# A change to a kernel

A Trainium2 kernel in raw Bass. Each change is traced through the code before it is run; then its result is given, and at the end why.

## The inputs

From the reference program:

~~~python
D_MODEL = 4096
BATCH = 1
SEQ = 256
DEPTH = 1
MEM_LEN = 256
MIX_WIDTH = D_MODEL
DIFF_WIDTH = MIX_WIDTH // 2
FOURIER_WIDTH = MIX_WIDTH // 4
MEM_WIDTH = MIX_WIDTH - DIFF_WIDTH - FOURIER_WIDTH
DIFF_HEAD_DIM = 128
DIFF_HEADS = DIFF_WIDTH // (2 * DIFF_HEAD_DIM)
DIFF_V_DIM = 2 * DIFF_HEAD_DIM
FOURIER_GROUPS = 4
FOURIER_GROUP_DIM = FOURIER_WIDTH // FOURIER_GROUPS
MEM_HEADS = 4
MEM_HEAD_DIM = MEM_WIDTH // MEM_HEADS
Q_BLOCK = 128
RMS_EPS = 1e-6
LAMBDA_STD = 0.1
SPLIT_WIDTHS = (DIFF_WIDTH, DIFF_WIDTH, DIFF_WIDTH, DIFF_WIDTH,
                FOURIER_WIDTH, FOURIER_WIDTH,
                MEM_WIDTH, MEM_WIDTH)
IN_COLS = 4 * DIFF_WIDTH + 2 * FOURIER_WIDTH + 2 * MEM_WIDTH
kernel_name = 'hybrid_diffattn_fnet_memxattn_encoder'
_drawn_inputs = setup_inputs
def setup_inputs(seed: int = 0) -> dict:
    key = jax.random.key(seed)
    ks = jax.random.split(key, 16)
    f32 = jnp.float32
    x = jax.random.normal(ks[0], (BATCH, SEQ, D_MODEL), f32)
    mem = jax.random.normal(ks[1], (BATCH, MEM_LEN, D_MODEL), f32)
    g_in = 1.0 + 0.02 * jax.random.normal(ks[2], (DEPTH, D_MODEL), f32)
    w_in = jax.random.normal(ks[3], (DEPTH, D_MODEL, IN_COLS), f32) * D_MODEL ** -0.5
    g_mem = 1.0 + 0.02 * jax.random.normal(ks[4], (DEPTH, D_MODEL), f32)
    w_mem_k = jax.random.normal(ks[5], (DEPTH, D_MODEL, MEM_WIDTH), f32) * D_MODEL ** -0.5
    w_mem_v = jax.random.normal(ks[6], (DEPTH, D_MODEL, MEM_WIDTH), f32) * D_MODEL ** -0.5
    lam_q1 = LAMBDA_STD * jax.random.normal(ks[7], (DEPTH, DIFF_HEAD_DIM), f32)
    lam_k1 = LAMBDA_STD * jax.random.normal(ks[8], (DEPTH, DIFF_HEAD_DIM), f32)
    lam_q2 = LAMBDA_STD * jax.random.normal(ks[9], (DEPTH, DIFF_HEAD_DIM), f32)
    lam_k2 = LAMBDA_STD * jax.random.normal(ks[10], (DEPTH, DIFF_HEAD_DIM), f32)
    g_subln = 1.0 + 0.02 * jax.random.normal(ks[11], (DEPTH, DIFF_V_DIM), f32)
    w_fourier = jax.random.normal(ks[12], (DEPTH, FOURIER_WIDTH, FOURIER_WIDTH), f32) * FOURIER_WIDTH ** -0.5
    w_out = jax.random.normal(ks[13], (DEPTH, MIX_WIDTH, D_MODEL), f32) * MIX_WIDTH ** -0.5
    g_final = 1.0 + 0.02 * jax.random.normal(ks[14], (D_MODEL,), f32)
    return {'x': x, 'mem': mem, 'g_in': g_in, 'w_in': w_in, 'g_mem': g_mem, 'w_mem_k': w_mem_k,
            'w_mem_v': w_mem_v, 'lam_q1': lam_q1, 'lam_k1': lam_k1, 'lam_q2': lam_q2, 'lam_k2': lam_k2,
            'g_subln': g_subln, 'w_fourier': w_fourier, 'w_out': w_out, 'g_final': g_final}
def setup_inputs(seed=0):
    import zlib
    import numpy as np
    out = dict(_drawn_inputs(seed))
    spreads = {}
    factors = {'g_in': 4.2,
     'g_mem': 8.0,
     'lam_k1': 45.6,
     'lam_q2': 5.559,
     'lam_k2': 3.766,
     'g_subln': 30.589,
     'g_final': 7.747,
     'lam_q1': 3.979}
    for name, (base, spread) in spreads.items():
        noise = np.random.default_rng([zlib.crc32(name.encode()), seed]).standard_normal(out[name].shape)
        drawn = base * np.exp(spread * noise) if base else spread * noise
        out[name] = __import__('jax').numpy.asarray(drawn.astype(out[name].dtype))
    for name, factor in factors.items():
        out[name] = (out[name] * factor).astype(out[name].dtype)
    return out
~~~

## The kernel

This version passes the check below. Parts that the changes do not touch are left out, as marked.

~~~python
import numpy as np
from contextlib import ExitStack
import concourse.bass as bass
from concourse import mybir
P = 128
D = 4096
T = 2
SEQ = T * P
CH = 512
KT = D // P
SLAB_KT = 2
SLABS = KT // SLAB_KT
RING = 4
F_WIDTH = D // 4
F_SLABS = F_WIDTH // P // SLAB_KT
HD = 256
N_PIECES = 16
LAG = 5
EPS = 1e-6
LAM_INIT = 0.8 - 0.6
DIFF_COLS, F_COLS, M_COLS = D // 2, D // 4, D // 4
COL_Q, COL_K, COL_V, COL_Z = 0, DIFF_COLS, 2 * DIFF_COLS, 3 * DIFF_COLS
COL_U = 4 * DIFF_COLS
COL_ZF = COL_U + F_COLS
COL_QM = COL_ZF + F_COLS
COL_ZM = COL_QM + M_COLS
DIFF_SCALE = 128.0 ** -0.5
MEM_SCALE = 256.0 ** -0.5
Y_ORDER = [6, 7, 0, 1, 2, 3, 4, 5]
J_QM, J_ZM, J_DIFF, J_U, J_ZF, J_WF = 4, 6, 8, 24, 26, 28
N_WF = J_WF * SLABS
N_OUT = N_WF + 2 * F_SLABS
OUT_JOBS = D // CH
ACT_COLS = 768
def hybrid_kernel(nc, x, mem, g_in, w_in, g_mem, w_mem_k, w_mem_v, lam_q1, lam_k1, lam_q2, lam_k2,
                  g_subln, w_fourier, w_out, g_final, dist_c, slope_c, dft_c, dft_half_c, out):
    f32, f32r = mybir.dt.float32, mybir.dt.float32r
    ALU, ACT, AX = mybir.AluOpType, mybir.ActivationFunctionType, mybir.AxisListType
    ds = bass.ds
    ctx = ExitStack()
    with ctx:
        KB = 1024
        def at(name, shape, dt, offset):
            return nc.alloc_sbuf_tensor_at(name, shape, dt, offset=offset)
        BASE = -(-nc.sbuf_base // 32) * 32
        A, B = BASE, BASE + 64 * KB
        RAW, HI, LO = BASE + 128 * KB, BASE + 144 * KB, BASE + 160 * KB
        W = BASE + 176 * KB
        SMALL = W + 28 * KB
        OV_HI, OV_LO = B + 24 * KB, B + 56 * KB
        xT_hi = at("xT_hi", [P, KT, SEQ], f32r, A)
        xT_lo = at("xT_lo", [P, KT, SEQ], f32r, A + 32 * KB)
        mT_hi = at("mT_hi", [P, KT, SEQ], f32r, B)
        mT_lo = at("mT_lo", [P, KT, SEQ], f32r, B + 32 * KB)
        yT_hi = at("yT_hi", [P, KT, SEQ], f32r, B)
        yT_lo = at("yT_lo", [P, KT, SEQ], f32r, B + 32 * KB)
        raw = at("raw", [P, RING, SLAB_KT, CH], f32, RAW)
        w_hi = at("w_hi", [P, RING, SLAB_KT, CH], f32r, HI)
        w_lo = at("w_lo", [P, RING, SLAB_KT, CH], f32r, LO)
        nat = at("nat", [P, T, CH], f32, W)
        qT = at("qT", [P, 4, SEQ], f32, W + 4 * KB)
        gate = at("gate", [P, T, CH], f32, W + 8 * KB)
        kmT = at("kmT", [P, 8, SEQ], f32, W + 12 * KB)
        vm = at("vm", [P, T, F_WIDTH], f32, W + 20 * KB)
        kT = at("kT", [P, 4, SEQ], f32, W + 12 * KB)
        v = at("v", [P, T, CH], f32, W + 16 * KB)
        lam_vecs = at("lam_vecs", [P, 4, P], f32, W)
        g_rows = at("g_rows", [KT, 2, P], f32, W + 2 * KB)
        stage = at("stage", [P, 4, T, SLAB_KT * P], f32, W + 4 * KB)
        fT_hi = at("fT_hi", [P, 8, SEQ], f32r, W + 12 * KB)
        fT_lo = at("fT_lo", [P, 8, SEQ], f32r, W + 20 * KB)
        gate1 = at("gate1", [P, T, CH], f32, W)
        dft = at("dft", [P, T, 2 * SEQ], f32, W + 4 * KB)
        probs = at("probs", [P, 2, 2, T, SEQ], f32, OV_HI)
        pT = at("pT", [P, 2, T, SEQ], f32, OV_LO)
        dist = at("dist", [P, T, SEQ], f32, OV_LO + 4 * KB)
        gsub = at("gsub", [P, HD], f32, OV_LO + 6 * KB)
        u = at("u", [P, 2, T, CH], f32, OV_HI)
        dft_half = at("dft_half", [P, T, SEQ], f32, W)
        aT = at("aT", [P, 4, SEQ], f32, OV_LO)
        f_all = at("f_all", [P, 4, SEQ], f32, OV_LO + 4 * KB)
        acc_out = at("acc_out", [P, T, D], f32, A)
        g_fin = at("g_fin", [P, D], f32, A + 32 * KB)
        junk_out = at("junk_out", [P, T, CH], f32, A + 48 * KB)
        small_at = [SMALL]
        def small(name, shape):
            h = at(name, shape, f32, small_at[0])
            small_at[0] += -(-4 * int(np.prod(shape[1:])) // 32) * 32
            return h
# ... lines 90 to 94 left out
        rstd = small("rstd", [P, 2, T])
# ... lines 96 to 114 left out
        acc = [ctx.enter_context(nc.psum_tensor(f"acc{i}", [P, T, CH], f32)) for i in range(2)]
        X = [ctx.enter_context(nc.psum_tensor(f"aux{i}", [P, CH], f32)) for i in range(4)]
        acc_banks = [[acc[i][:, t, :] for t in range(T)] for i in range(2)]
        wf_banks = [[X[0][:], X[1][:]], [X[2][:], X[3][:]]]
        def sem(name):
            return ctx.enter_context(nc.semaphore(name))
# ... lines 121 to 123 left out
        slab_used = sem("slab_used")
# ... lines 125 to 129 left out
        evac_act = sem("evac_act")
        evac_dve = sem("evac_dve")
        nat_transposed = sem("nat_transposed")
        natT_act = sem("natT_act")
        natT_dve = sem("natT_dve")
# ... lines 135 to 138 left out
        probs_transposed = sem("probs_transposed")
        pT_act = sem("pT_act")
        pT_dve = sem("pT_dve")
        pv_done = sem("pv_done")
# ... lines 143 to 159 left out
        dft_landed = sem("dft_landed")
# ... lines 161 to 186 left out
        gfin_landed = sem("gfin_landed")
        def diff_job(g, part):
            return g * 4 + (J_DIFF + part)
        def piece_of_input(i):
            c = (i % N_PIECES) * SLAB_KT * P
            return (mem if i < N_PIECES else x)[:, c:c + SLAB_KT * P].rearrange("(t p) n -> p t n", p=P)
        def piece_bank(i):
            return X[i % 4] if i < N_PIECES else X[i % 2]
        def slab0(job):
            return job * SLABS
        block = ctx.enter_context(nc.Block())
        @block.sync
        def _(sp):
            def load_slab(w, row0, col, s, n0, q0):
                if not (isinstance(n0, int) and n0 + s < RING):
                    sp.wait_ge(lo_ready, n0 + (s - RING + 1))
                src = w[row0:row0 + SLAB_KT * P, :].rearrange("(k p) n -> p k n", p=P)
                sp.dma_start(raw[:, s % RING], src[:, :, ds(col, CH)]).then_inc(raw_landed[s % RING], 16)
            def load_job(w, col, job):
                for s in range(SLABS):
                    load_slab(w, s * SLAB_KT * P, col, s, slab0(job), 4 * job)
            for i in range(4):
                sp.dma_start(stage[:, i], piece_of_input(i)).then_inc(piece_landed[i], 16)
                if i >= 1:
                    load_slab(w_mem_k, (i - 1) * SLAB_KT * P, 0, i - 1, 0, 0)
            for s in range(3, SLABS):
                load_slab(w_mem_k, s * SLAB_KT * P, 0, s, 0, 0)
            for j in range(1, 4):
                load_job((w_mem_k, w_mem_v)[j % 2], (j // 2) * CH, j)
            for j, col in ((4, COL_QM), (5, COL_QM + CH), (6, COL_ZM), (7, COL_ZM + CH)):
                load_job(w_in, col, j)
            with sp.Fori(0, 4) as g:
                for part, col in enumerate((COL_Q, COL_K, COL_V, COL_Z)):
                    load_job(w_in, g * CH + col, diff_job(g, part))
            sp.wait_ge(scores_done, 6)
            sp.dma_start(dft[:], dft_c.rearrange("(t p) n -> p t n", p=P)).then_inc(dft_landed, 16)
            sp.dma_start(dft_half[:], dft_half_c.rearrange("(t p) n -> p t n", p=P)).then_inc(dft_landed, 16)
            for j, col in ((24, COL_U), (25, COL_U + CH), (26, COL_ZF), (27, COL_ZF + CH)):
                load_job(w_in, col, j)
            for c in range(2):
                for s in range(F_SLABS):
                    n0 = N_WF + c * F_SLABS
                    load_slab(w_fourier, s * SLAB_KT * P, c * CH, s, n0, n0 // RING)
            with sp.Fori(0, OUT_JOBS) as n:
                for s in range(SLABS):
                    row = (Y_ORDER[s // 2] * 4 + (s % 2) * SLAB_KT) * P
                    col = n * CH if row else n * SLABS * (CH // SLABS)
                    load_slab(w_out, row, col, s, n * SLABS + N_OUT, 0)
            for t in range(T):
                for c, cols in enumerate((slice(D - CH, D), slice(2 * ACT_COLS, D - CH))):
                    sp.wait_ge(dve_done_out, 2 * t + c + 1)
                    sp.dma_start(out[t * P:(t + 1) * P, cols], acc_out[:, t, cols]).then_inc(stored, 16)
            sp.wait_ge(stored, 16 * 8)
        @block.tensor
        def _(pe):
            def slab(s, n0, src_hi, src_lo, banks, last):
                pe.wait_ge(lo_ready, n0 + (s + 1))
                r = s % RING
                for k in range(SLAB_KT):
                    kt = s * SLAB_KT + k
                    for t in range(T):
                        o = banks[t]
                        a_hi = src_hi[:, kt, t * P:(t + 1) * P]
                        a_lo = src_lo[:, kt, t * P:(t + 1) * P]
                        end = last and k == SLAB_KT - 1
                        nc.tensor.matmul(o, a_hi, w_hi[:, r, k, :], start=(kt == 0), stop=False)
                        nc.tensor.matmul(o, a_hi, w_lo[:, r, k, :], start=False, stop=False)
                        ins = nc.tensor.matmul(o, a_lo, w_hi[:, r, k, :], start=False, stop=end)
                ins.then_inc(slab_used, 1)
            def bank_free(job):
                pe.wait_ge(evac_act, job - 1)
                pe.wait_ge(evac_dve, job - 1)
            def transposes(banks, src, blocks, block0=0):
                for b in range(blocks):
                    for t in range(T):
                        o = (b % 2) * SEQ + t * P
                        ins = nc.tensor.transpose(banks[b // 2][:, o:o + P],
                                                  src[:, t, b * P:(b + 1) * P], ident[:])
                return ins
            def transpose_nat(use, job):
                pe.wait_ge(evac_act, job + 1)
                pe.wait_ge(evac_dve, job + 1)
                transposes(X[2:4], nat, 4).then_inc(nat_transposed, 1)
            def transpose_y(slot, src, banks):
                pe.wait_ge(y_ready, slot + 1)
                transposes(banks, src, 4).then_inc(y_transposed, 1)
            def transpose_probs(use, first_map_stride):
                pe.wait_ge(probs_ready, use + 1)
                for h in range(2):
                    for kt in range(T):
                        for t in range(T):
                            ins = nc.tensor.transpose(X[h][:, kt * SEQ + t * P:kt * SEQ + (t + 1) * P],
                                                      probs[:, h, 0, t, kt * P:(kt + 1) * P], ident[:])
                ins.then_inc(probs_transposed, 1)
            def times_v(use, v_of_head):
                pe.wait_ge(pT_act, use + 1)
                pe.wait_ge(pT_dve, use + 1)
                for h in range(2):
                    for t in range(T):
                        for kt in range(T):
                            ins = nc.tensor.matmul(X[2 + h][:, t * HD:(t + 1) * HD],
                                                   pT[:, h, kt, t * P:(t + 1) * P], v_of_head(h, kt),
                                                   start=(kt == 0), stop=(kt == T - 1))
                ins.then_inc(pv_done, 1)
            pe.wait_ge(ident_ready, 2)
            pe.wait_ge(gains_landed, 16 * 2)
# ... lines 293 to 295 left out
            def transpose_piece(i):
                pe.wait_ge(piece_landed[i % 4], 16 * (i // 4 + 1))
                if i == 0:
                    pe.wait_ge(gT_ready, 1)
                if i >= 4:
                    pe.wait_ge(piece_lo, i - 3 if i < N_PIECES else i - 1)
                transposes([piece_bank(i)], stage[:, i % 4], 2).then_inc(piece_transposed, 1)
            transpose_piece(0)
            transpose_piece(1)
            for n in range(4 * SLABS):
# ... lines 306 to 310 left out
                if job in (1, 3) and s == 7:
                    pe.wait_ge(piece_lo, N_PIECES)
                    if job == 3:
                        pe.wait_ge(natT_act, 1)
                        pe.wait_ge(natT_dve, 1)
                    transpose_nat(job // 2, job - 1)
                if n < N_PIECES:
# ... lines 318 to 321 left out
            def scores_mem(j):
                if j == 0:
                    pe.wait_ge(piece_lo, 2 * N_PIECES)
                else:
                    pe.wait_ge(pT_act, j)
                    pe.wait_ge(pT_dve, j)
                pe.wait_ge(natT_act, 3 + j)
                pe.wait_ge(natT_dve, 3 + j)
                for h in range(2):
                    for t in range(T):
# ... lines 332 to 336 left out
            def mem_v(j):
                return lambda h, kt: vm[:, kt, (2 * j + h) * HD:(2 * j + h + 1) * HD]
            pe.wait_ge(piece_lo, 2 * N_PIECES)
            for job in range(4, 8):
                bank_free(job)
                for s in range(SLABS):
                    if job in (5, 6) and s == 7:
                        pe.wait_ge(natT_act, job - 3)
                        pe.wait_ge(natT_dve, job - 3)
                        transpose_nat(job - 3, job - 1)
                    if job in (5, 6) and s == 13:
# ... lines 348 to 350 left out
                    if job == 6 and s == 14:
                        pe.wait_ge(evac_act, 4)
                        pe.wait_ge(evac_dve, 4)
                        times_v(0, mem_v(0))
                    if job == 7 and s == 9:
# ... lines 356 to 360 left out
            def x_job(job, parity, steps):
                bank_free(job)
                for s in range(SLABS):
                    if s in steps:
                        steps[s]()
                    slab(s, slab0(job), xT_hi, xT_lo, acc_banks[parity], s == SLABS - 1)
            def finish_step(slot):
                return {13: lambda: (pe.wait_ge(pT_act, slot + 1), pe.wait_ge(pT_dve, slot + 1),
                                     transpose_y(slot, gate, X[0:2]))}
            def scores_diff(g):
                pe.wait_ge(natT_act, g * 2 + 6)
                pe.wait_ge(natT_dve, g * 2 + 6)
                pe.wait_ge(yT_lo_ready, g + 2)
                for h in range(2):
                    for c in range(2):
                        for t in range(T):
                            b = 2 * h + c
                            ins = nc.tensor.matmul(X[b][:, t * SEQ:(t + 1) * SEQ],
                                                   qT[:, b, t * P:(t + 1) * P], kT[:, b, :],
                                                   start=True, stop=True)
                ins.then_inc(scores_done, 1)
            def rest_of_group(g):
                x_job(diff_job(g, 1), 1, {7: lambda: transpose_nat(g * 2 + 4, diff_job(g, 0))})
                def transpose_k():
                    pe.wait_ge(natT_act, g * 2 + 5)
                    pe.wait_ge(natT_dve, g * 2 + 5)
                    transpose_nat(g * 2 + 5, diff_job(g, 1))
                x_job(diff_job(g, 2), 0, {7: transpose_k, 13: lambda: scores_diff(g)})
                def pv():
                    pe.wait_ge(evac_act, diff_job(g, 2) + 1)
                    pe.wait_ge(evac_dve, diff_job(g, 2) + 1)
                    times_v(g + 2, lambda h, kt: v[:, kt, h * HD:(h + 1) * HD])
                x_job(diff_job(g, 3), 1, {9: lambda: transpose_probs(g + 2, 2), 15: pv})
            x_job(J_DIFF, 0, finish_step(1))
            with pe.Fori(0, 3) as g:
                rest_of_group(g)
                x_job(diff_job(g, 4), 0, finish_step(g + 2))
            rest_of_group(3)
            def dft_positions(c):
                pe.wait_ge(evac_act, J_U + c + 1)
                pe.wait_ge(evac_dve, J_U + c + 1)
                if c == 0:
                    pe.wait_ge(dft_landed, 32)
                    pe.wait_ge(yT_lo_ready, 6)
# ... lines 405 to 412 left out
            def dft_channels(c):
                pe.wait_ge(aT_act, c + 1)
                pe.wait_ge(aT_dve, c + 1)
                for co in range(4):
                    for part, cols in enumerate((slice(0, P + 1), slice(P + 1, SEQ))):
                        for b in range(2):
                            o = (co % 2) * SEQ
                            col = part * SEQ + (co % 2) * P
                            ins = nc.tensor.matmul(X[co // 2][:, o + cols.start:o + cols.stop],
                                                   dft[:, b, col:col + P], aT[:, (co // 2) * 2 + b, cols],
                                                   start=(b == 0), stop=(b == 1))
                ins.then_inc(dft_chan_done, 1)
# ... lines 425 to 451 left out
        def _(act):
# ... lines 453 to 456 left out
            def hi_slab(s, n0, q0):
                act.wait_ge(raw_landed[s % RING], (q0 + (s // RING + 1)) * 16)
                if not (isinstance(n0, int) and n0 + s < RING):
                    act.wait_ge(slab_used, n0 + (s - RING + 1))
                nc.scalar.activation(w_hi[:, s % RING], raw[:, s % RING], ACT.Copy).then_inc(hi_ready, 1)
            def piece(i):
                which, k0 = i // N_PIECES, (i % N_PIECES) * SLAB_KT
                dst = (mT_hi, xT_hi)[which]
                act.wait_ge(piece_landed[i % 4], 16 * (i // 4 + 1))
                act.wait_ge(piece_transposed, i + 1)
                if i == 0:
                    act.wait_ge(gT_ready, 1)
                for k in range(SLAB_KT):
                    ins = nc.scalar.activation(dst[:, k0 + k, :], piece_bank(i)[:, k * SEQ:(k + 1) * SEQ], ACT.Copy,
                                               scale=gT[:, which, k0 + k:k0 + k + 1])
                ins.then_inc(piece_hi, 1)
            def piece_squares(i):
                which = i // N_PIECES
                if i:
                    act.wait_ge(piece_squared, i)
                    if 4 <= i + 3 < 2 * N_PIECES:
                        act.dma_start(stage[:, (i + 3) % 4], piece_of_input(i + 3)
                                      ).then_inc(piece_landed[(i + 3) % 4], 16)
                for t in range(T):
                    ins = nc.scalar.activation(junk[:, t, :], stage[:, i % 4, t, :], ACT.Square,
                                               accum_out=ssq[:, which, t, i % N_PIECES:i % N_PIECES + 1])
                ins.then_inc(piece_squared, 1)
            def evac(job, parity, dst, scale, nat_use=None):
                act.wait_ge(slab_used, slab0(job) + SLABS)
                if nat_use is not None:
                    act.wait_ge(nat_transposed, nat_use)
                nc.scalar.activation(dst, acc[parity][:, 0, :], ACT.Copy, scale=scale).then_inc(evac_act, 1)
            def natT(use, dst):
                act.wait_ge(nat_transposed, use + 1)
                nc.scalar.activation(dst, X[2][:], ACT.Copy).then_inc(natT_act, 1)
            def pT_out(use):
                act.wait_ge(probs_transposed, use + 1)
                nc.scalar.activation(pT[:, 0], X[0][:], ACT.Copy).then_inc(pT_act, 1)
            def exp_mem(j):
                act.wait_ge(max_ready, j + 1)
                for h in range(2):
                    for t in range(T):
                        ins = nc.scalar.activation(probs[:, h, 0, t, :], X[h][:, t * SEQ:(t + 1) * SEQ], ACT.Exp,
                                                   bias=negmax[:, h, 0, t:t + 1],
                                                   accum_out=rowsum[:, h, 0, t:t + 1])
                ins.then_inc(probs_ready, 1)
            def exp_diff(g, h):
                act.wait_ge(max_ready, g * 2 + (3 + h))
                for c in range(2):
                    for t in range(T):
                        ins = nc.scalar.activation(probs[:, h, c, t, :], probs[:, h, c, t, :], ACT.Exp,
                                                   bias=negmax[:, h, c, t:t + 1],
                                                   accum_out=rowsum[:, h, c, t:t + 1])
                ins.then_inc(exp_ready, 1)
            def gate_exp(job, parity, dst, y_before):
                act.wait_ge(slab_used, slab0(job) + SLABS)
                if not isinstance(y_before, int) or y_before:
                    act.wait_ge(y_transposed, y_before)
                for t in range(T):
                    ins = nc.scalar.activation(dst[:, t, :], acc[parity][:, t, :], ACT.Exp,
                                               scale=rstd_neg[:, t:t + 1])
                ins.then_inc(evac_act, 1)
            def yT_out(slot, banks):
                act.wait_ge(y_transposed, slot + 1)
                for i in range(2):
                    ins = nc.scalar.activation(yT_hi[:, ds(slot * 4 + 2 * i, 2), :], banks[i][:], ACT.Copy)
                ins.then_inc(yT_hi_ready, 1)
            def squares_o(g):
                act.wait_ge(pv_done, g + 3)
                for h in range(2):
                    for t in range(T):
                        ins = nc.scalar.activation(probs[:, h, 1, t, :], X[2 + h][:, t * HD:(t + 1) * HD],
                                                   ACT.Square, scale=HD ** -0.5,
                                                   accum_out=ssq_o[:, h, t:t + 1])
                ins.then_inc(ssq_o_ready, 1)
# ... lines 532 to 570 left out
                        yT_out(0, X[2:4])
                    hi_slab(s, slab0(job), 4 * job)
            def x_job(job, steps):
                for s in range(SLABS):
                    if s in steps:
                        steps[s]()
                    hi_slab(s, slab0(job), job * 4)
            def finish_steps(slot, job):
                return {LAG: lambda: gate_exp(job - 1, 1, gate, slot)}
            def rest_of_group(g):
                x_job(diff_job(g, 1), {2: lambda: yT_out(g + 1, X[0:2]),
                                       LAG: lambda: evac(diff_job(g, 0), 0, nat[:, 0, :], rstd_q[:, 0:1], g * 2 + 4),
                                       12: lambda: natT(g * 2 + 4, qT[:, 0:2, :])})
                x_job(diff_job(g, 2), {LAG: lambda: evac(diff_job(g, 1), 1, nat[:, 0, :], rstd[:, 1, 0:1], g * 2 + 5),
                                       12: lambda: natT(g * 2 + 5, kT[:, 0:2, :])})
                x_job(diff_job(g, 3), {4: lambda: exp_diff(g, 0), 5: lambda: exp_diff(g, 1),
                                       8: lambda: evac(diff_job(g, 2), 0, v[:, 0, :], rstd[:, 1, 0:1]),
                                       14: lambda: pT_out(g + 2)})
            x_job(J_DIFF, finish_steps(1, J_DIFF))
            with act.Fori(0, 3) as g:
                rest_of_group(g)
                x_job(diff_job(g, 4), {3: lambda: squares_o(g), **finish_steps(g + 2, diff_job(g, 4))})
            rest_of_group(3)
            def aT_out(c):
                act.wait_ge(dft_pos_done, c + 1)
                for b in range(2):
                    ins = nc.scalar.activation(aT[:, b, :], X[b][:, 0:SEQ], ACT.Copy)
                ins.then_inc(aT_act, 1)
            def even_odd_out(c):
                act.wait_ge(dft_chan_done, c + 1)
                for i in range(2):
                    ins = nc.scalar.activation(u[:, c, i, :], X[i][:], ACT.Copy)
                ins.then_inc(eo_ready, 1)
            def fT_hi_out(c):
                act.wait_ge(f_step, 3 * c + 3)
                nc.scalar.activation(fT_hi[:, 4 * c:4 * c + 4, :], f_all[:], ACT.Copy).then_inc(fT_hi_ready, 1)
            x_job(24, {3: lambda: squares_o(3), **finish_steps(5, 24)})
            x_job(25, {2: lambda: yT_out(5, X[0:2]), LAG: lambda: evac(24, 0, u[:, 0, 0, :], rstd[:, 1, 0:1]), 12: lambda: aT_out(0)})
# ... lines 609 to 617 left out
            def squares_out(n):
                for t in range(T):
                    act.wait_ge(summed_out, n * 2 + (t + 1))
                    nc.scalar.activation(junk_out[:, t, :], acc_out[:, t, ds(n * CH, CH)], ACT.Square,
                                         scale=D ** -0.5,
                                         accum_out=ssq_f[:, t, ds(n, 1)]).then_inc(squared_out, 1)
            def out_job(n, steps):
                for s in range(SLABS):
                    if s in steps:
                        steps[s]()
                    hi_slab(s, n * SLABS + N_OUT, n * 4 + N_OUT // RING)
# ... lines 629 to 634 left out
            for t in range(T):
                for c in range(2):
                    cols = slice(ACT_COLS * c, ACT_COLS * (c + 1))
                    nc.scalar.activation(acc_out[:, t, cols], acc_out[:, t, cols], ACT.Copy,
                                         scale=rstd_f[:, t:t + 1]).then_inc(act_done_out, 1)
                    act.wait_ge(act_done_out, 2 * t + c + 1)
                    act.dma_start(out[t * P:(t + 1) * P, cols], acc_out[:, t, cols]).then_inc(stored, 16)
        @block.vector
        def _(dve):
            def lo_slab(s, n0):
                dve.wait_ge(hi_ready, n0 + (s + 1))
                nc.vector.tensor_tensor(w_lo[:, s % RING], raw[:, s % RING], w_hi[:, s % RING].bitcast(f32),
                                        ALU.subtract).then_inc(lo_ready, 1)
            def piece(i):
                which, k0 = i // N_PIECES, (i % N_PIECES) * SLAB_KT
                hi, lo = ((mT_hi, mT_lo), (xT_hi, xT_lo))[which]
                dve.wait_ge(piece_hi, i + 1)
                for k in range(SLAB_KT):
                    ins = nc.vector.scalar_tensor_tensor(
                        lo[:, k0 + k, :], piece_bank(i)[:, k * SEQ:(k + 1) * SEQ], gT[:, which, k0 + k:k0 + k + 1],
                        hi[:, k0 + k, :].bitcast(f32), ALU.mult, ALU.subtract)
                ins.then_inc(piece_lo, 1)
            def evac(job, parity, dst, scale, nat_use=None):
                dve.wait_ge(slab_used, slab0(job) + SLABS)
                if nat_use is not None:
                    dve.wait_ge(nat_transposed, nat_use)
                nc.vector.tensor_scalar(dst, acc[parity][:, 1, :], scale, None, ALU.mult).then_inc(evac_dve, 1)
            def natT(use, dst):
                dve.wait_ge(nat_transposed, use + 1)
                nc.vector.tensor_copy(dst, X[3][:].rearrange("p (b n) -> p b n", b=2)).then_inc(natT_dve, 1)
            def pT_out(use):
                dve.wait_ge(probs_transposed, use + 1)
                nc.vector.tensor_copy(pT[:, 1], X[1][:].rearrange("p (b n) -> p b n", b=2)).then_inc(pT_dve, 1)
            def max_mem(j):
                dve.wait_ge(scores_done, j + 1)
                for h in range(2):
                    ins = nc.vector.tensor_reduce(negmax[:, h, 0, :], X[h][:].rearrange("p (t n) -> p t n", t=T),
                                                  AX.X, ALU.max, negate=True)
                ins.then_inc(max_ready, 1)
            def max_diff(g, h):
                dve.wait_ge(scores_done, g + 3)
                for c in range(2):
                    nc.vector.scalar_tensor_tensor(
                        probs[:, h, c], dist[:], slopes[:, ds(g * 2 + h, 1)],
                        X[2 * h + c][:].rearrange("p (t n) -> p t n", t=T),
                        ALU.mult, ALU.add).then_inc(max_step, 1)
                dve.wait_ge(max_step, g * 4 + (2 * h + 2))
                nc.vector.tensor_reduce(negmax[:, h], probs[:, h], AX.X, ALU.max, negate=True).then_inc(max_ready, 1)
            def combine(g, h):
                dve.wait_ge(exp_ready, g * 2 + (h + 1))
                nc.vector.reciprocal(rinv[:, h], rowsum[:, h]).then_inc(comb_step, 1)
                dve.wait_ge(comb_step, g * 8 + (4 * h + 1))
                nc.vector.tensor_scalar(rinv[:, h, 1, :], rinv[:, h, 1, :], lam_neg[:, 0:1], None,
                                        ALU.mult).then_inc(comb_step, 1)
                dve.wait_ge(comb_step, g * 8 + (4 * h + 2))
                for t in range(T):
                    nc.vector.tensor_scalar(probs[:, h, 1, t, :], probs[:, h, 1, t, :],
                                            rinv[:, h, 1, t:t + 1], None, ALU.mult).then_inc(comb_step, 1)
                dve.wait_ge(comb_step, g * 8 + (4 * h + 4))
                for t in range(T):
                    ins = nc.vector.scalar_tensor_tensor(probs[:, h, 0, t, :], probs[:, h, 0, t, :],
                                                         rinv[:, h, 0, t:t + 1], probs[:, h, 1, t, :],
                                                         ALU.mult, ALU.add)
                if h == 1:
                    ins.then_inc(probs_ready, 1)
            def gate_a(job, use, buf):
                dve.wait_ge(evac_act, job + 1)
                nc.vector.tensor_scalar(buf[:], buf[:], 1.0, None, ALU.add).then_inc(gate_step, 1)
                dve.wait_ge(gate_step, use * 3 + 1)
                nc.vector.reciprocal(buf[:, 0, :], buf[:, 0, :]).then_inc(gate_step, 1)
            def gate_b(use, buf):
                nc.vector.reciprocal(buf[:, 1, :], buf[:, 1, :]).then_inc(gate_step, 1)
            def gate_gain(use, sub):
                if sub is not None:
                    dve.wait_ge(gate_step, use * 3 + 3)
                    for t in range(T):
                        for h in range(2):
                            g_ = gate[:, t, h * HD:(h + 1) * HD]
                            nc.vector.tensor_tensor(g_, g_, gsub[:], ALU.mult).then_inc(gsub_step, 1)
            def gate_c(use, parity, buf, sub=None):
                dve.wait_ge(gate_step, use * 3 + 3)
                if sub is not None:
                    dve.wait_ge(gsub_step, sub * 4 + 4)
                for t in range(T):
                    ins = nc.vector.scalar_tensor_tensor(buf[:, t, :], acc[parity][:, t, :], rstd[:, 1, t:t + 1],
                                                         buf[:, t, :], ALU.mult, ALU.mult)
                ins.then_inc(evac_dve, 1)
            def y_attention(job, scale):
                dve.wait_ge(evac_dve, job + 1)
                for h in range(2):
                    for t in range(T):
                        g_ = gate[:, t, h * HD:(h + 1) * HD]
                        ins = nc.vector.scalar_tensor_tensor(g_, X[2 + h][:, t * HD:(t + 1) * HD],
                                                             scale(h, t), g_, ALU.mult, ALU.mult)
                ins.then_inc(y_ready, 1)
            def rinv_of_mem(j):
                dve.wait_ge(probs_ready, j + 1)
                nc.vector.reciprocal(rinv_mem[:, j], rowsum[:, :, 0, :]).then_inc(rinv_mem_ready, 1)
            def y_mem(j, job):
                dve.wait_ge(pv_done, j + 1)
                dve.wait_ge(rinv_mem_ready, j + 1)
                y_attention(job, lambda h, t: rinv_mem[:, j, h, t:t + 1])
            def y_diff(g, job):
                dve.wait_ge(rstd_o_ready, g + 1)
                y_attention(job, lambda h, t: rstd_o[:, h, t:t + 1])
            def yT_out(slot, banks):
                dve.wait_ge(yT_hi_ready, slot + 1)
                for i in range(2):
                    ins = nc.vector.tensor_tensor(yT_lo[:, ds(slot * 4 + 2 * i, 2), :],
                                                  banks[i][:].rearrange("p (b n) -> p b n", b=2),
                                                  yT_hi[:, ds(slot * 4 + 2 * i, 2), :].bitcast(f32), ALU.subtract)
                ins.then_inc(yT_lo_ready, 1)
# ... lines 747 to 749 left out
            for n in range(4 * SLABS):
# ... lines 751 to 756 left out
                if n == 7:
                    dve.wait_ge(small_landed, 16 * 5)
                    for i in range(2):
                        nc.vector.tensor_tensor(lam_vecs[:, 2 * i, :], lam_vecs[:, 2 * i, :],
                                                lam_vecs[:, 2 * i + 1, :], ALU.mult).then_inc(lam_step, 1)
                    dve.wait_ge(lam_step, 2)
                    nc.vector.tensor_reduce(lam_prod[:, :, 0], lam_vecs[:, 0:4:2, :], AX.X,
                                            ALU.add).then_inc(lam_sums, 1)
                if n == 13:
                    dve.wait_ge(lam_exp, 1)
                    nc.vector.tensor_tensor(lam_neg[:], lam_prod[:, 1, :], lam_prod[:, 0, :],
                                            ALU.subtract).then_inc(lam_step, 1)
                    dve.wait_ge(lam_step, 3)
                    nc.vector.tensor_scalar(lam_neg[:], lam_neg[:], -LAM_INIT, None, ALU.add).then_inc(lam_step, 1)
# ... lines 771 to 784 left out
            for job in range(4, 8):
                for s in range(SLABS):
# ... lines 787 to 811 left out
                    if job == 4 and s == 8:
                        dve.wait_ge(const_landed, 32)
                        nc.vector.tensor_scalar(gsub[:], gsub[:], 1.0 - LAM_INIT, None, ALU.mult).then_inc(lam_step, 1)
                        dve.wait_ge(lam_step, 5)
                    lo_slab(s, slab0(job))
            def x_job(job, steps):
                for s in range(SLABS):
                    if s in steps:
                        steps[s]()
                    lo_slab(s, slab0(job))
            def finish_steps(slot, job, y, sub):
                def last():
                    gate_c(slot, 1, gate, sub)
                return {LAG: lambda: gate_a(job - 1, slot, gate), LAG + 1: lambda: gate_b(slot, gate),
                        LAG + 2: lambda: gate_gain(slot, sub), LAG + 3: last, LAG + 4: y}
            def rest_of_group(g):
                x_job(diff_job(g, 1), {2: lambda: yT_out(g + 1, X[0:2]),
                                       LAG: lambda: evac(diff_job(g, 0), 0, nat[:, 1, :], rstd_q[:, 1:2], g * 2 + 4),
                                       12: lambda: natT(g * 2 + 4, qT[:, 2:4, :])})
                x_job(diff_job(g, 2), {LAG: lambda: evac(diff_job(g, 1), 1, nat[:, 1, :], rstd[:, 1, 1:2], g * 2 + 5),
                                       12: lambda: natT(g * 2 + 5, kT[:, 2:4, :])})
                x_job(diff_job(g, 3), {2: lambda: max_diff(g, 0), 3: lambda: max_diff(g, 1),
                                       6: lambda: combine(g, 0), 7: lambda: combine(g, 1),
                                       8: lambda: evac(diff_job(g, 2), 0, v[:, 1, :], rstd[:, 1, 1:2]),
                                       14: lambda: pT_out(g + 2)})
            x_job(J_DIFF, finish_steps(1, J_DIFF, lambda: y_mem(1, J_DIFF - 1), None))
            with dve.Fori(0, 3) as g:
                rest_of_group(g)
                job = diff_job(g, 4)
                x_job(job, finish_steps(g + 2, job, lambda: y_diff(g, job - 1), g))
            rest_of_group(3)
            def aT_out(c):
                dve.wait_ge(dft_pos_done, c + 1)
                for b in (2, 3):
                    ins = nc.vector.tensor_copy(aT[:, b, :], X[b][:, 0:SEQ])
                ins.then_inc(aT_dve, 1)
            def all_positions(c):
                dve.wait_ge(eo_ready, c + 1)
                if c:
                    dve.wait_ge(fT_lo_ready, c)
                eo = u[:, c].rearrange("p i (b n) -> p (i b) n", b=2)
                nc.vector.tensor_copy(f_all[:, :, 0:P + 1:P], eo[:, :, 0:P + 1:P]).then_inc(f_step, 1)
                nc.vector.tensor_tensor(f_all[:, :, 1:P], eo[:, :, 1:P], eo[:, :, P + 1:SEQ],
                                        ALU.subtract).then_inc(f_step, 1)
                nc.vector.tensor_tensor(f_all[:, :, P + 1:SEQ][:, :, ::-1], eo[:, :, 1:P], eo[:, :, P + 1:SEQ],
                                        ALU.add).then_inc(f_step, 1)
            def fT_lo_out(c):
                dve.wait_ge(fT_hi_ready, c + 1)
                nc.vector.tensor_tensor(fT_lo[:, 4 * c:4 * c + 4, :], f_all[:],
                                        fT_hi[:, 4 * c:4 * c + 4, :].bitcast(f32),
                                        ALU.subtract).then_inc(fT_lo_ready, 1)
            x_job(24, finish_steps(5, 24, lambda: y_diff(3, 23), 3))
            x_job(25, {2: lambda: yT_out(5, X[0:2]), LAG: lambda: evac(24, 0, u[:, 0, 1, :], rstd[:, 1, 1:2]), 12: lambda: aT_out(0)})
# ... lines 865 to 877 left out
            def y_fourier(c, buf):
                dve.wait_ge(slab_used, N_WF + (c + 1) * F_SLABS)
                dve.wait_ge(evac_dve, J_ZF + c + 1)
                for t in range(T):
                    ins = nc.vector.tensor_tensor(buf[:, t, :], wf_banks[c][t], buf[:, t, :], ALU.mult)
                    ins.then_inc((gate_step, y_ready)[t], 1)
            def residual(n, parity):
                dve.wait_ge(slab_used, n * SLABS + (N_OUT + SLABS))
                for t in range(T):
                    ins = nc.vector.tensor_tensor(acc_out[:, t, ds(n * CH, CH)], acc[parity][:, t, :],
                                                  acc_out[:, t, ds(n * CH, CH)], ALU.add)
                    ins.then_inc(summed_out, 1)
            def out_job(n, steps):
                for s in range(SLABS):
                    if s in steps:
                        steps[s]()
                    lo_slab(s, n * SLABS + N_OUT)
# ... lines 895 to 916 left out
            def chain(ins):
                steps[0] += 1
                ins.then_inc(pool_step, 1)
                pool.wait_ge(pool_step, steps[0])
# ... lines 921 to 970 left out
_INS = ['x', 'mem', 'g_in', 'w_in', 'g_mem', 'w_mem_k', 'w_mem_v', 'lam_q1', 'lam_k1', 'lam_q2', 'lam_k2',
        'g_subln', 'w_fourier', 'w_out', 'g_final']
_FLAT = {'x', 'mem', 'w_in', 'w_mem_k', 'w_mem_v', 'w_fourier', 'w_out'}
def _constants():
    i = np.arange(SEQ, dtype=np.int64)
    dist = np.abs(i[:, None] - i[None, :]).astype(np.float32)
    slopes = np.array([[-2.0 ** -(h + 1) for h in range(8)]], dtype=np.float32)
    angle = 2.0 * np.pi * ((i[:, None] * i[None, :]) % SEQ).astype(np.float64) / SEQ
    dft = (np.concatenate([np.cos(angle), np.sin(angle)], axis=1) / 16.0).astype(np.float32)
    half = np.concatenate([dft[:, 0:P + 1], dft[:, SEQ + 1:SEQ + P]], axis=1)
    return {'dist': dist, 'slope': slopes, 'dft': dft, 'dft_half': half}
def kernel(**inputs):
# ... lines 983 to 988 left out
    for name in _INS:
# ... lines 990 to 993 left out
        args.append(nc.dram_tensor(f"in_{name}_dram", a.shape, _mybir.dt.from_np(a.dtype), kind="ExternalInput").ap())
    for name, a in _constants().items():
        arrays[f"const_{name}_dram"] = a
        args.append(nc.dram_tensor(f"const_{name}_dram", a.shape, _mybir.dt.from_np(a.dtype),
                                   kind="ExternalInput").ap())
    args.append(nc.dram_tensor("out_0_dram", (SEQ, D), _mybir.dt.float32, kind="ExternalOutput").ap())
# ... lines 1000 to 1003 left out
~~~

## The check

Each version is built for the chip and then run in the instruction-level simulator with its race detector on. The run must end, and the outputs must be finite and agree with the reference within bounds. A version can fail by a data race, a semaphore race, a deadlock, NaN or inf, wrong values, a read of memory that it has not written, or a refusal by the build. The simulator fills memory that was never written with NaN and refuses most reads of bytes that still belong to an earlier tile.

## Change 1, to the kernel above

~~~diff
--- before.py
+++ after.py
@@ -62,8 +62,12 @@
         gate = at("gate", [P, T, CH], f32, W + 8 * KB)
         kmT = at("kmT", [P, 8, SEQ], f32, W + 12 * KB)
         vm = at("vm", [P, T, F_WIDTH], f32, W + 20 * KB)
-        kT = at("kT", [P, 4, SEQ], f32, W + 12 * KB)
-        v = at("v", [P, T, CH], f32, W + 16 * KB)
+        qT_hi = at("qT_hi", [P, 4, SEQ], f32r, W + 4 * KB)
+        kT_hi = at("kT_hi", [P, 4, SEQ], f32r, W + 12 * KB)
+        v_hi = at("v_hi", [P, T, CH], f32r, W + 16 * KB)
+        qT_lo = at("qT_lo", [P, 4, SEQ], f32r, W + 20 * KB)
+        kT_lo = at("kT_lo", [P, 4, SEQ], f32r, W + 24 * KB)
+        v_lo = at("v_lo", [P, T, CH], f32r, W)
         lam_vecs = at("lam_vecs", [P, 4, P], f32, W)
         g_rows = at("g_rows", [KT, 2, P], f32, W + 2 * KB)
         stage = at("stage", [P, 4, T, SLAB_KT * P], f32, W + 4 * KB)
@@ -73,6 +77,8 @@
         dft = at("dft", [P, T, 2 * SEQ], f32, W + 4 * KB)
         probs = at("probs", [P, 2, 2, T, SEQ], f32, OV_HI)
         pT = at("pT", [P, 2, T, SEQ], f32, OV_LO)
+        pT_hi = at("pT_hi", [P, 2, T, SEQ], f32r, OV_LO)
+        pT_lo = at("pT_lo", [P, 2, 2, T, SEQ], f32r, OV_HI)
         dist = at("dist", [P, T, SEQ], f32, OV_LO + 4 * KB)
         gsub = at("gsub", [P, HD], f32, OV_LO + 6 * KB)
         u = at("u", [P, 2, T, CH], f32, OV_HI)
@@ -220,8 +226,10 @@
                     load_job(w_in, g * CH + col, diff_job(g, part))
             sp.wait_ge(scores_done, 6)
             sp.dma_start(dft[:], dft_c.rearrange("(t p) n -> p t n", p=P)).then_inc(dft_landed, 16)
+            load_job(w_in, COL_U, 24)
+            sp.wait_ge(pv_done, 6)
             sp.dma_start(dft_half[:], dft_half_c.rearrange("(t p) n -> p t n", p=P)).then_inc(dft_landed, 16)
-            for j, col in ((24, COL_U), (25, COL_U + CH), (26, COL_ZF), (27, COL_ZF + CH)):
+            for j, col in ((25, COL_U + CH), (26, COL_ZF), (27, COL_ZF + CH)):
                 load_job(w_in, col, j)
             for c in range(2):
                 for s in range(F_SLABS):
@@ -245,14 +253,13 @@
                 for k in range(SLAB_KT):
                     kt = s * SLAB_KT + k
                     for t in range(T):
-                        o = banks[t]
-                        a_hi = src_hi[:, kt, t * P:(t + 1) * P]
-                        a_lo = src_lo[:, kt, t * P:(t + 1) * P]
-                        end = last and k == SLAB_KT - 1
-                        nc.tensor.matmul(o, a_hi, w_hi[:, r, k, :], start=(kt == 0), stop=False)
-                        nc.tensor.matmul(o, a_hi, w_lo[:, r, k, :], start=False, stop=False)
-                        ins = nc.tensor.matmul(o, a_lo, w_hi[:, r, k, :], start=False, stop=end)
+                        ins = product(banks[t], src_hi[:, kt, t * P:(t + 1) * P], src_lo[:, kt, t * P:(t + 1) * P],
+                                      w_hi[:, r, k, :], w_lo[:, r, k, :], kt == 0, last and k == SLAB_KT - 1)
                 ins.then_inc(slab_used, 1)
+            def product(o, a_hi, a_lo, b_hi, b_lo, start, stop):
+                nc.tensor.matmul(o, a_hi, b_hi, start=start, stop=False)
+                nc.tensor.matmul(o, a_hi, b_lo, start=False, stop=False)
+                return nc.tensor.matmul(o, a_lo, b_hi, start=False, stop=stop)
             def bank_free(job):
                 pe.wait_ge(evac_act, job - 1)
                 pe.wait_ge(evac_dve, job - 1)
@@ -375,9 +382,9 @@
                     for c in range(2):
                         for t in range(T):
                             b = 2 * h + c
-                            ins = nc.tensor.matmul(X[b][:, t * SEQ:(t + 1) * SEQ],
-                                                   qT[:, b, t * P:(t + 1) * P], kT[:, b, :],
-                                                   start=True, stop=True)
+                            ins = product(X[b][:, t * SEQ:(t + 1) * SEQ],
+                                          qT_hi[:, b, t * P:(t + 1) * P], qT_lo[:, b, t * P:(t + 1) * P],
+                                          kT_hi[:, b, :], kT_lo[:, b, :], True, True)
                 ins.then_inc(scores_done, 1)
             def rest_of_group(g):
                 x_job(diff_job(g, 1), 1, {7: lambda: transpose_nat(g * 2 + 4, diff_job(g, 0))})
@@ -389,7 +396,17 @@
                 def pv():
                     pe.wait_ge(evac_act, diff_job(g, 2) + 1)
                     pe.wait_ge(evac_dve, diff_job(g, 2) + 1)
-                    times_v(g + 2, lambda h, kt: v[:, kt, h * HD:(h + 1) * HD])
+                    pe.wait_ge(pT_act, g + 3)
+                    pe.wait_ge(pT_dve, g + 3)
+                    for h in range(2):
+                        cols = slice(h * HD, (h + 1) * HD)
+                        for t in range(T):
+                            q = slice(t * P, (t + 1) * P)
+                            for kt in range(T):
+                                ins = product(X[2 + h][:, t * HD:(t + 1) * HD],
+                                              pT_hi[:, h, kt, q], pT_lo[:, h, 1, kt, q],
+                                              v_hi[:, kt, cols], v_lo[:, kt, cols], kt == 0, kt == T - 1)
+                    ins.then_inc(pv_done, 1)
                 x_job(diff_job(g, 3), 1, {9: lambda: transpose_probs(g + 2, 2), 15: pv})
             x_job(J_DIFF, 0, finish_step(1))
             with pe.Fori(0, 3) as g:
@@ -489,6 +506,21 @@
             def natT(use, dst):
                 act.wait_ge(nat_transposed, use + 1)
                 nc.scalar.activation(dst, X[2][:], ACT.Copy).then_inc(natT_act, 1)
+            def natT_hi(use, dst):
+                act.wait_ge(nat_transposed, use + 1)
+                for i in range(2):
+                    ins = nc.scalar.activation(dst[:, 2 * i:2 * i + 2, :], X[2 + i][:], ACT.Copy)
+                ins.then_inc(natT_act, 1)
+            def evac_v(g):
+                act.wait_ge(slab_used, slab0(diff_job(g, 2)) + SLABS)
+                for t in range(T):
+                    ins = nc.scalar.activation(v_hi[:, t, :], acc[0][:, t, :], ACT.Copy, scale=rstd[:, 1, t:t + 1])
+                ins.then_inc(evac_act, 1)
+            def pT_hi_out(g):
+                act.wait_ge(probs_transposed, g + 3)
+                for h in range(2):
+                    ins = nc.scalar.activation(pT_hi[:, h], X[h][:], ACT.Copy)
+                ins.then_inc(pT_act, 1)
             def pT_out(use):
                 act.wait_ge(probs_transposed, use + 1)
                 nc.scalar.activation(pT[:, 0], X[0][:], ACT.Copy).then_inc(pT_act, 1)
@@ -580,12 +612,12 @@
             def rest_of_group(g):
                 x_job(diff_job(g, 1), {2: lambda: yT_out(g + 1, X[0:2]),
                                        LAG: lambda: evac(diff_job(g, 0), 0, nat[:, 0, :], rstd_q[:, 0:1], g * 2 + 4),
-                                       12: lambda: natT(g * 2 + 4, qT[:, 0:2, :])})
+                                       12: lambda: natT_hi(g * 2 + 4, qT_hi)})
                 x_job(diff_job(g, 2), {LAG: lambda: evac(diff_job(g, 1), 1, nat[:, 0, :], rstd[:, 1, 0:1], g * 2 + 5),
-                                       12: lambda: natT(g * 2 + 5, kT[:, 0:2, :])})
+                                       12: lambda: natT_hi(g * 2 + 5, kT_hi)})
                 x_job(diff_job(g, 3), {4: lambda: exp_diff(g, 0), 5: lambda: exp_diff(g, 1),
-                                       8: lambda: evac(diff_job(g, 2), 0, v[:, 0, :], rstd[:, 1, 0:1]),
-                                       14: lambda: pT_out(g + 2)})
+                                       8: lambda: evac_v(g),
+                                       14: lambda: pT_hi_out(g)})
             x_job(J_DIFF, finish_steps(1, J_DIFF))
             with act.Fori(0, 3) as g:
                 rest_of_group(g)
@@ -662,6 +694,25 @@
             def natT(use, dst):
                 dve.wait_ge(nat_transposed, use + 1)
                 nc.vector.tensor_copy(dst, X[3][:].rearrange("p (b n) -> p b n", b=2)).then_inc(natT_dve, 1)
+            def natT_lo(use, hi, lo):
+                dve.wait_ge(natT_act, use + 1)
+                for i in range(2):
+                    b = slice(2 * i, 2 * i + 2)
+                    ins = nc.vector.tensor_tensor(lo[:, b, :], X[2 + i][:].rearrange("p (b n) -> p b n", b=2),
+                                                  hi[:, b, :].bitcast(f32), ALU.subtract)
+                ins.then_inc(natT_dve, 1)
+            def evac_v(g):
+                dve.wait_ge(evac_act, diff_job(g, 2) + 1)
+                for t in range(T):
+                    ins = nc.vector.scalar_tensor_tensor(v_lo[:, t, :], acc[0][:, t, :], rstd[:, 1, t:t + 1],
+                                                         v_hi[:, t, :].bitcast(f32), ALU.mult, ALU.subtract)
+                ins.then_inc(evac_dve, 1)
+            def pT_lo_out(g):
+                dve.wait_ge(pT_act, g + 3)
+                for h in range(2):
+                    ins = nc.vector.tensor_tensor(pT_lo[:, h, 1], X[h][:].rearrange("p (b n) -> p b n", b=2),
+                                                  pT_hi[:, h].bitcast(f32), ALU.subtract)
+                ins.then_inc(pT_dve, 1)
             def pT_out(use):
                 dve.wait_ge(probs_transposed, use + 1)
                 nc.vector.tensor_copy(pT[:, 1], X[1][:].rearrange("p (b n) -> p b n", b=2)).then_inc(pT_dve, 1)
@@ -827,13 +878,13 @@
             def rest_of_group(g):
                 x_job(diff_job(g, 1), {2: lambda: yT_out(g + 1, X[0:2]),
                                        LAG: lambda: evac(diff_job(g, 0), 0, nat[:, 1, :], rstd_q[:, 1:2], g * 2 + 4),
-                                       12: lambda: natT(g * 2 + 4, qT[:, 2:4, :])})
+                                       12: lambda: natT_lo(g * 2 + 4, qT_hi, qT_lo)})
                 x_job(diff_job(g, 2), {LAG: lambda: evac(diff_job(g, 1), 1, nat[:, 1, :], rstd[:, 1, 1:2], g * 2 + 5),
-                                       12: lambda: natT(g * 2 + 5, kT[:, 2:4, :])})
+                                       12: lambda: natT_lo(g * 2 + 5, kT_hi, kT_lo)})
                 x_job(diff_job(g, 3), {2: lambda: max_diff(g, 0), 3: lambda: max_diff(g, 1),
                                        6: lambda: combine(g, 0), 7: lambda: combine(g, 1),
-                                       8: lambda: evac(diff_job(g, 2), 0, v[:, 1, :], rstd[:, 1, 1:2]),
-                                       14: lambda: pT_out(g + 2)})
+                                       8: lambda: evac_v(g),
+                                       14: lambda: pT_lo_out(g)})
             x_job(J_DIFF, finish_steps(1, J_DIFF, lambda: y_mem(1, J_DIFF - 1), None))
             with dve.Fori(0, 3) as g:
                 rest_of_group(g)
~~~

### Trace

1. The diff, hunk by hunk.
- Tensors: `kT`, `v` go. New f32r tensors of 4 KiB each: `qT_hi` W+4, `kT_hi` W+12, `v_hi` W+16, `qT_lo` W+20, `kT_lo` W+24, `v_lo` W+0 (over `nat`).
- `pT_hi` at OV_LO (over `pT`); `pT_lo`, 8 KiB, at OV_HI (over `probs`).
- SP: `dft_half` moves behind job 24's loads and `wait_ge(pv_done, 6)`.
- PE: the three matmuls become `product`, used by `slab`, `scores_diff` and `pv`.
- ACT: `natT_hi`, `evac_v`, `pT_hi_out`, with `natT_act`, `evac_act`, `pT_act`.
- DVE: `natT_lo`, `evac_v`, `pT_lo_out`, with `natT_dve`, `evac_dve`, `pT_dve`.
- Both `rest_of_group` step tables call the new helpers.

2. `product` in `slab`. Operands, start and stop are the same as before: start on the first matmul if `kt == 0`, stop on the third. `slab_used` still sits on the returned last matmul. It is defined before any call. Nothing changes numerically here.

3. `product` in scores. For each `b`, t=0 fills columns 0..255 and t=1 fills 256..511 of bank `X[b]`. Does t=1's start break t=0? The Trainium skill's PSUM page says a first matmul clears the bits of the whole bank, not the data. The three matmuls of t=0 are already issued and nothing more accumulates there. In `pv`, kt=0 starts and kt=1 accumulates before t=1 starts. Six matmuls form each sum, with one group open per bank. Intact.

4. Operand legality. Each f32r tensor is written through its f32r handle: hi by `activation`, lo by `tensor_tensor` or `scalar_tensor_tensor`. DVE reads one PSUM tensor plus an SBUF hi in each instruction. Both matmul operands are f32r. Moving width is 256, stationary width 128. `pT_lo[:, h, 1, kt, q]` is a [P,128] slice, as required.

5. q and k, g=0. PE `transpose_nat(4, 8)` in job 9 raises `nat_transposed` to 5. ACT waits 5 and copies X[2], X[3] into four blocks of `qT_hi`; `natT_act` becomes 5 on the second copy. DVE `wait_ge(natT_act, use + 1)` is 5, then it subtracts from both banks. So ACT and DVE never read one bank together. `transpose_k` waits both at g*2+5 = 5 before overwriting X[2:4]. Scores wait 6. At g=3 the uses are 10 and 11 and scores wait 12. One increment per use is preserved.

6. Does `qT_lo` or `kT_lo` trample `vm` (W+20..28)? The last `vm` reader is `times_v` for memory pair 1, whose call is in left-out lines near job 7. DVE's `y_mem(1, ...)` in job 8 runs `dve.wait_ge(pv_done, j + 1)` = 2, before DVE writes `qT_lo` in job 9. Closed by that wait. `kT_lo` ends at W+28 KiB, exactly where `SMALL` begins.

7. Reuse across groups. ACT rewrites all of `qT_hi` at g=1 after `nat_transposed` 7. PE raised that after scores of g=0, which had waited `natT_dve` 6, so DVE's read of `qT_hi` is also past. TensorE matmuls complete in program order per the Trainium skill's tensor page. The same chain covers `kT_hi`, both lo tensors and ACT's writes to the blocks that DVE used to write in the memory phase.

8. v, g=0. ACT `evac_v` waits `slab_used` for job 10 complete, reads both banks of acc[0], then `evac_act` reaches 11. DVE waits `diff_job(g, 2) + 1` = 11 and reads acc[0] and `v_hi`. PE starts job 12 in acc[0] after `bank_free(12)`, both at 11, which covers both readers. Meanwhile PE writes acc[1]. g=3: job 22, both 23, before job 24. Holds.

9. `v_lo` over `nat`. Is K's `nat` still being transposed? K's transposition is at slab 7 of job 10. DVE writes `v_lo` after ACT saw all of job 10 in `slab_used`, so PE has read `nat`. In the other direction, the next `nat` writes come in job 13 and wait for job 12's slabs, behind `pv` on PE at slab 15 of job 11. `pv` had waited `evac_dve` 11, ordering DVE's `v_lo` write before ACT's new `nat[:, 0]`. Ordered both ways.

10. Probability split. PE transposes into X[0], X[1] (`probs_transposed` 3 at g=0). ACT waits g+3 = 3 and writes `pT_hi`; DVE waits `pT_act` 3 and writes `pT_lo[:, h, 1]`. That region is `probs[:, h, 1]`, not the `probs[:, h, 0]` just transposed. Its last reader is `combine` on DVE itself, earlier in its FIFO and behind `probs_ready`→PE→ACT→`pT_act`. Good for g=0 and g=3 alike.

11. Who overwrites `pT_lo`? `squares_o` writes `probs[:, h, 1, t]` on ACT, behind `act.wait_ge(pv_done, g + 3)`. `pv` increments on its last matmul, so its reads are over. `transpose_y` rewrites X[0:2] only after pT_act and pT_dve at slot+1 = g+3. `pT_hi` of the next group follows PE's `pv` through `probs_transposed`. `dist` at OV_LO+4 KiB starts where `pT_hi` ends.

12. `u` after group 3: DVE writes `u[:, 0, 1]` over `probs[:, 0, 1]` in job 25, after job 24's slabs, hence after `pv`; ACT's squares precede DVE's `y_diff(3, 23)` via `rstd_o_ready`, whose producer is left out and unchanged. No new exposure.

13. `dft_half` at W..W+2 KiB overlaps `v_lo`. pv_done totals 2 memory + 4 diff = 6, so the DMA follows the last `pv`. `dft` at W+4 overlaps only `qT_hi`, free after scores_done 6. Can PE wait for ever on `dft_landed` 32? SP issues all of job 24's loads first; pv_done 6 comes in job 23 and needs only slabs already loaded. `dft_positions` is partly left out, but its wait needs both DMAs and follows job 24's evacuation. No cycle. `fT_lo` and `fT_hi` come later, downstream of PE work after scores and `pv`.

14. Cycle inside job 11: PE slab 15 waits pT_dve; DVE step 14 waits pT_act; ACT step 14 waits `probs_transposed` from PE slab 9; that waits `probs_ready` from DVE step 7. Steps only descend, and at most four ring slots ahead are needed. In job 10, scores at slab 13 wait on DVE step 12, which needs PE slab 7. Terminates.

15. Values. hi·hi + hi·lo + lo·hi drops only lo·lo, as in the projections. `evac_v` subtracts `v_hi` from acc·rstd with the same `rstd[:, 1, t:t+1]`. Memory attention keeps its f32 path. Left-out lines might name `kT` or `v`, which the printed text cannot settle; all printed uses are replaced.

16. Forecast: a pass. The riskiest new access is `v_lo` over `nat` and under the later `dft_half` DMA, closed by `sp.wait_ge(pv_done, 6)` and by `evac_v`'s wait on `slab_used`.

Verdict before the run: it passes the check (chance of passing: 90 in 100).

### Result

The version passed the check.

## Why change 1 passed

A near version failed with a data race:

~~~text
RaceCondition: Single-core race (core 0)
READ(v_lo_68) without proper synchronization with prior op WRITE(dft_half_83) that updates dft_landed to 32, but this READ only waited on dft_landed >= 0. The prior op is SDMA packets on HWDGE queue of SP (qSPDynamicHW) engines 0,1,2,3,4,5,6,7,8,9,10,11,12,13,14,15 (#389 on engine 0).
Prior Instruction I-903 :  SP DMACopy out=[dt.float32@dft_half_83_set:[[512, 128], [256, 2], [1, 256]]] in=[dt.float32@const_dft_half_dram_set:[[256, 128], [32768, 2], [1, 256]]] queue=qSPDynamicHW mode=Copy oob_is_err=True cce_op=AluOpType.bypass single_packet=False ant_dge_precooked=True  update:S[dft_landed]+=16
[cut]
~~~

From that version to this one:

~~~diff
--- before.py
+++ after.py
@@ -227,6 +227,8 @@
             sp.wait_ge(scores_done, 6)
             sp.dma_start(dft[:], dft_c.rearrange("(t p) n -> p t n", p=P)).then_inc(dft_landed, 16)
+            load_job(w_in, COL_U, 24)
+            sp.wait_ge(pv_done, 6)
             sp.dma_start(dft_half[:], dft_half_c.rearrange("(t p) n -> p t n", p=P)).then_inc(dft_landed, 16)
-            for j, col in ((24, COL_U), (25, COL_U + CH), (26, COL_ZF), (27, COL_ZF + CH)):
+            for j, col in ((25, COL_U + CH), (26, COL_ZF), (27, COL_ZF + CH)):
                 load_job(w_in, col, j)
             for c in range(2):
~~~

The weakest place is `v_lo`, which occupies W to W+4 KiB. `dft_half` takes W to W+2 KiB of the same bytes, and `pv` in job 23 reads `v_lo` after the last scores.

In the kernel before the change these bytes held only `nat` during the differential groups (`lam_vecs` is earlier, `gate1` is not yet in use), and its last transposition precedes the scores on PE, so `sp.wait_ge(scores_done, 6)` was enough. Now the last reader is the sixth `pv_done` increment (2 memory, 4 differential), and `sp.wait_ge(pv_done, 6)` stands before the `dft_half` DMA.

The near version lacks that wait and starts the DMA before job 24's loads. Its message names the pair: the `v_lo_68` read, and the SP write of `dft_half_83`, with `dft_landed >= 0` waited.

The moved `load_job(w_in, COL_U, 24)` also orders the DMA. Its last slab waits `lo_ready` n0+12, which needs `hi_ready` n0+12 and `slab_used` n0+8, and PE counts that after `pv`. Either line alone would therefore likely do (not run).

The deciding rule comes from the code and the message: an overwriting DMA must be ordered after the last reader of every tensor on its bytes, here by a wait.

In the other direction `v_lo` is written after `evac_act` 11 (g=0), so K's `nat` transposition is past.

On a chip. No chip run of this version is shown, and a pass in the simulator leaves that open.

The trace in hindsight. Step 13 decided it, with step 9 for `nat`. Two slips, neither decisive. Step 14: "Steps only descend"; the chain is 15, 14, 14, 9, 7, since DVE step 14 waits on ACT step 14, which is harmless because ACT waits on PE there. Step 13: "overlaps only `qT_hi`"; W+4 to W+8 KiB also holds the f32 `qT` and part of `stage`, both finished by then. The other counts hold when redone.

Steps 6, 12, 13 and 15 leaned partly on left-out lines; for this build the pass settles step 15's doubt about stale `kT` or `v` names and step 13's about `dft_positions`.

To carry over. When a new operand is placed over a scratch buffer and is read later than the old tenant was, recheck every later DMA into those bytes: it must be ordered after the new last reader, by a wait that counts that reader or by a chain of waits that follows it.
